# A change to a kernel

A Trainium2 kernel in Tile. Each change is traced through the code before it is run; then its result is given, and at the end why.

## The inputs

From the reference program:

~~~python
D_MODEL = 1024
BATCH = 1
SEQ = 1024
DEPTH = 1
CHUNK = 64
N_META = 16
Q_BLOCK = 128
SB_HEADS = 8
SB_HEAD_DIM = 64
SB_WIDTH = SB_HEADS * SB_HEAD_DIM
SB_SCALE = SB_HEAD_DIM ** -0.5
HG_HEADS = 4
HG_KEY_DIM = 128
HG_VAL_DIM = 128
HG_KEY_WIDTH = HG_HEADS * HG_KEY_DIM
HG_VAL_WIDTH = HG_HEADS * HG_VAL_DIM
HG_SCALE = HG_KEY_DIM ** -0.5
N_BRANCH = 2
SPLIT_SIZES = (SB_WIDTH, SB_WIDTH, SB_WIDTH, SB_WIDTH,
               HG_KEY_WIDTH, HG_KEY_WIDTH, HG_VAL_WIDTH, HG_VAL_WIDTH,
               D_MODEL, D_MODEL)
IN_COLS = sum(SPLIT_SIZES)
EPS = 1e-6
kernel_name = "hybrid_stickbreak_hgrn2_block"
_drawn_inputs = setup_inputs
def setup_inputs(seed: int = 0) -> dict:
    key = jax.random.key(seed)
    ks = jax.random.split(key, 10)
    f32 = jnp.float32
    x = jax.random.normal(ks[0], (BATCH, SEQ, D_MODEL), f32)
    meta = jax.random.normal(ks[1], (N_META, D_MODEL), f32)
    norm_g = 1.0 + 0.02 * jax.random.normal(ks[2], (DEPTH, D_MODEL), f32)
    w_in = jax.random.normal(ks[3], (DEPTH, D_MODEL, IN_COLS), f32) * D_MODEL ** -0.5
    w_sb_out = jax.random.normal(ks[4], (DEPTH, SB_WIDTH, D_MODEL), f32) * SB_WIDTH ** -0.5
    w_hg_out = jax.random.normal(ks[5], (DEPTH, HG_VAL_WIDTH, D_MODEL), f32) * HG_VAL_WIDTH ** -0.5
    w_out = jax.random.normal(ks[6], (DEPTH, D_MODEL, D_MODEL), f32) * D_MODEL ** -0.5
    hg_norm_g = 1.0 + 0.02 * jax.random.normal(ks[7], (DEPTH, HG_VAL_WIDTH), f32)
    hg_lb_logits = 0.1 * jax.random.normal(ks[8], (DEPTH + 1, HG_KEY_WIDTH), f32)
    final_norm_g = 1.0 + 0.02 * jax.random.normal(ks[9], (D_MODEL,), f32)
    return {"x": x, "meta": meta, "norm_g": norm_g, "w_in": w_in, "w_sb_out": w_sb_out,
            "w_hg_out": w_hg_out, "w_out": w_out, "hg_norm_g": hg_norm_g,
            "hg_lb_logits": hg_lb_logits, "final_norm_g": final_norm_g}
def setup_inputs(seed=0):
    import zlib
    import numpy as np
    out = dict(_drawn_inputs(seed))
    spreads = {}
    factors = {'meta': 4.542,
     'norm_g': 5.076,
     'hg_norm_g': 8.0,
     'hg_lb_logits': 8.0,
     'final_norm_g': 2.851}
    for name, (base, spread) in spreads.items():
        noise = np.random.default_rng([zlib.crc32(name.encode()), seed]).standard_normal(out[name].shape)
        drawn = base * np.exp(spread * noise) if base else spread * noise
        out[name] = __import__('jax').numpy.asarray(drawn.astype(out[name].dtype))
    for name, factor in factors.items():
        out[name] = (out[name] * factor).astype(out[name].dtype)
    return out
~~~

## The kernel

This version passes the check below. Parts that the changes do not touch are left out, as marked.

~~~python
from contextlib import ExitStack
import concourse.bass as bass
import concourse.tile as tile
from concourse import mybir
from concourse.masks import make_identity
from concourse._compat import with_exitstack
F32 = mybir.dt.float32
F32R = mybir.dt.float32r
U8 = mybir.dt.uint8
AF = mybir.ActivationFunctionType
ALU = mybir.AluOpType
PSUM = bass.MemoryType.PSUM
P = 128
D = 1024
NC = D // P
SEQ = 1024
NM = 16
L = SEQ + NM
NB = SEQ // P
EPS = 1e-6
LEAD_A = 4000.0
LEAD_B = 2000.0
FRONT = 0.6
HP = 200
SH = 2
SL = 2
CUT = 8
HT = 512
NSLOT = 7
SB_SCALE = 64 ** -0.5
HG_SCALE = 128 ** -0.5
C_Q, C_K, C_V, C_SG, C_HQ, C_HF, C_HI, C_HG, C_GS, C_GH = (
    0, 512, 1024, 1536, 2048, 2560, 3072, 3584, 4096, 5120)
REAL = [(NM, 512), (NM + 512, 512)]
FULL = [(0, 348), (348, 346), (694, 346)]
QUART = [(0, 256), (256, 256), (512, 256), (768, 272)]
N_GS = 6
WS = 456
FILL = (2, 1, 1, 2)
@with_exitstack
def block_kernel(ctx: ExitStack, tc: tile.TileContext, x, meta, norm_g, w_in, w_sb_out,
                 w_hg_out, w_out, hg_norm_g, hg_lb_logits, final_norm_g, out):
    nc = tc.nc
    V, S, G, T = nc.vector, nc.scalar, nc.gpsimd, nc.tensor
    base = ctx.enter_context(tc.tile_pool(name="sb", bufs=1))
    psum = ctx.enter_context(tc.tile_pool(name="ps", bufs=1, space=PSUM))
    dram = ctx.enter_context(tc.tile_pool(name="dr", bufs=1, space=bass.MemoryType.DRAM))
    uid = [0]
    def nm(s):
        uid[0] += 1
        return f"{s}_{uid[0]}"
    BUFS = {"wr": 2, "wh": 2, "wl": 2, "stk": 6, "q": 2, "ab": 4, "v": 4, "pt": 2, "wt": 2, "y": 4, "ve": 2,
            "s4": 5, "st": 3, "sg": 3, "xb": 9, "sq": 2,  "pw": NSLOT, "su": 2, "co": 2, "ch": 1, "x11": 1}
    PB = {"acc": 3, "z": 2, "tr": 2, "av": 1}
    HOME = ("ident", "mhalf", "lbl", "hgg", "s4", "uh", "ul", "wr", "wh", "wl", "sg", "ones", "lb", "lbd", "omlb")
    here = [base]
    def sb(tag, shape, dt=F32):
        p = base if tag in HOME else here[-1]
        return p.tile(shape, dt, tag=tag, name=nm(tag), bufs=BUFS.get(tag, 1))
    def ps(tag):
        return psum.tile([P, 512], F32, tag=tag, name=nm(tag), bufs=PB[tag])
    def kept(name, shape, dt=F32):
        return dram.tile(shape, dt, tag=name, name=nm(name))
    def phase(name):
        return tc.tile_pool(name=name, bufs=1, reuse_waits="tile")
    ident = sb("ident", [P, P])
# ... lines 67 to 69 left out
    S.activation(sb("s4", [P, 8]), mhalf, AF.Square)
    def rsqrt_mean(ss, n, width):
        r = sb("s4", [P, 8])
        G.tensor_scalar(r[:, :width], ss, 1.0 / n, EPS, op0=ALU.mult, op1=ALU.add)
        G.tensor_tensor(r[:, :width], r[:, :width], mhalf[:, :width], op=ALU.pow)
        return r
    half_rows = []
    def fetch_w(src, col, chunks):
        if chunks > NC // 2:
            raw = sb("wr", [P, NC, P])
        else:
            if not half_rows:
                t = sb("wl", [P, 2, NC // 2, P])
                half_rows.extend((t[:, 0], t[:, 1]))
            half_rows.reverse()
            raw = half_rows[0]
        nc.sync.dma_start(raw[:, :chunks], src[:, col:col + P].rearrange("(c p) n -> p c n", p=P))
        return raw
    def load_w(src, col, chunks, raw=None, tags=("wh", "wl"), eng=G):
        if raw is None:
            raw = fetch_w(src, col, chunks)
# ... lines 91 to 110 left out
    SUM = {}
# ... lines 112 to 122 left out
    FIRST = [C_HI + P * h for h in range(4)]
# ... lines 124 to 140 left out
    def stats(b):
        v = blk[b]
        rows, ss, r = v["rows"], sb("s4", [P, 8]), sb("s4", [P, 8])
        sq = sb("sq", [P, D + 1], mybir.dt.bfloat16)
        S.activation(sq[:rows], eps_x[b][:rows], AF.Square, scale=D ** -0.5, accum_out=ss[:rows, 0:1])
        v["ss"], v["r"] = ss, r
    def root(b):
        v = blk[b]
        rows, ss, r = v["rows"], v["ss"], v["r"]
        G.tensor_tensor(r[:rows, 0:1], ss[:rows, 0:1], mhalf[:rows, 0:1], op=ALU.pow)
    def scaled(b):
        v = blk[b]
        rows, xs = v["rows"], xbs[b]
        for cs in ((slice(0, 512), slice(512, D)) if b < 2 else (slice(0, D),)):
            V.scalar_tensor_tensor(xs[:rows, cs], xs[:rows, cs], v["r"][:rows, 0:1], gbc[:rows, cs],
                                   op0=ALU.mult, op1=ALU.mult)
    def turned(b, c4):
        v = blk[b]
        rows = v["rows"]
        tp = ps(("tr", "z")[b % 2]).rearrange("p (c n) -> p c n", c=4)
        for c in range(4):
            T.transpose(tp[:, c, :rows], xbs[b][:rows, (c4 * 4 + c) * P:(c4 * 4 + c + 1) * P], ident[:rows, :rows])
        v["tp", c4] = tp[:, :, :rows]
    def part_of(b, c4):
        v = blk[b]
        return slice(c4 * 4, c4 * 4 + 4), slice(v["t0"], v["t0"] + v["rows"])
    def high_part(b, c4):
        cs, tt = part_of(b, c4)
        S.activation(uh[:, cs, tt], blk[b]["tp", c4], AF.Copy)
    def low_part(b, c4):
        cs, tt = part_of(b, c4)
        V.tensor_tensor(ul[:, cs, tt], blk[b]["tp", c4], uh[:, cs, tt].bitcast(F32), op=ALU.subtract)
    def whole(b, c4):
        v = blk[b]
        v["x"] = xbs[b].rearrange("p (c n) -> p c n", c=NC)
        S.activation(v["x"][:, c4 * 4:c4 * 4 + 4, :v["rows"]], v["tp", c4], AF.Copy)
    FURTHER = {}
    def further(b):
        lo, hi = (NM if b == 0 else 0), blk[b + 4]["rows"]
# ... lines 180 to 183 left out
        V.tensor_tensor(x11, x12, x11, op=ALU.subtract)
        V.tensor_tensor(x12, x22, x12, op=ALU.subtract)
        V.tensor_tensor(x22, x22, x11, op=ALU.subtract)
        V.tensor_tensor(x21, x21, x22, op=ALU.subtract)
# ... lines 188 to 190 left out
    def group(src, col, chunks, pieces, operand, evac, begin=None, after=(), w=None, fetch=None):
        return dict(src=src, col=col, chunks=chunks, pieces=pieces, operand=operand, evac=evac, begin=begin,
                    after=list(after), w=w, fetch=fetch)
    def u_operand(c, t0, n):
        return uh[:, c, t0:t0 + n], ul[:, c, t0:t0 + n]
    def proj(col, pieces, evac, begin=None, after=()):
        return group(w_in[0], col, NC, pieces, u_operand, evac, begin, after)
    def ensure(g):
        if "quanta" not in g and g["w"] is None:
            if g["fetch"]:
                g["fetch"]()
            g["w"] = load_w(g["src"], g["col"], g["chunks"])
    def piece_quanta(g, t0, n, first):
# ... lines 204 to 206 left out
            def emit():
                if k0 == 0:
                    first()
                    box["acc"] = ps("acc")
                acc = box["acc"][:, :n]
                h, lo = g["w"]
                for k in range(k0, k1):
                    c, part = divmod(k, 3)
                    a = (h, h, lo)[part][:, c]
                    b = g["operand"](c, t0, n)[(0, 1, 0)[part]]
                    T.matmul(acc, a, b, start=(k == 0), stop=(k == total - 1))
                if k1 == total:
                    g["evac"](acc, t0, n)
            return (max(n, 256) * (k1 - k0) / 2.4, emit)
        return [quantum(k, k + 3) for k in range(0, total, 3)]
    def stream(groups, nxt=None):
        q, pend = [], []
        for i, g in enumerate(groups):
            if "quanta" in g:
                q, pend = q + pend + g["quanta"], []
                continue
            follow = groups[i + 1] if i + 1 < len(groups) else nxt
            def first(g=g, follow=follow, state=[]):
                if not state:
                    state.append(1)
                    ensure(g)
                    if g["begin"]:
                        g["begin"]()
                    if follow is not None:
                        ensure(follow)
            qs = []
            for t0, n in g["pieces"]:
                qs += piece_quanta(g, t0, n, first)
            late, pend = pend, g["after"]
            for k, x in enumerate(late):
                qs.insert(4 + 3 * k, x)
            q += qs
        return q + pend
    def emit_all(q):
        for _, fn in q:
            fn()
    fillq = []
    done = [0.0, 0.0]
    def interleave(steps, lead=0.0):
        for _, fill in steps:
            fillq.extend(fill)
        for main, fill in steps:
            base = done[1]
            done[1] += sum(w for w, _ in fill)
            total = sum(w for w, _ in main)
            span = done[1] - base
            m = 0.0
            for w, fn in main:
                fn()
                m += w
                target = base + span * m / total + lead
                while fillq and done[0] < target:
                    fw, ff = fillq.pop(0)
                    ff()
                    done[0] += fw
    def keep_raw(to):
        def ev(acc, t0, n):
            c = sb("sg", [P, 512])
            S.activation(c[:, :n], acc, AF.Copy)
            nc.scalar.dma_start(to[:, t0:t0 + n], c[:, :n])
        return ev
# ... lines 273 to 277 left out
    def high_w(i):
        raw = raws[i]
        h, lo = (w3[:, 0], w3[:, 1]) if i == 2 else (sb("wh", [P, NC, P], F32R), sb("wl", [P, NC, P], F32R))
        first_w[i] = h, lo
        for c in range(0, NC, SH):
            S.activation(h[:, c:c + SH], raw[:, c:c + SH], AF.Copy)
    def low_w(i, c):
        h, lo = first_w[i]
        cs = slice(c * SL, c * SL + SL)
        V.tensor_tensor(lo[:, cs], raws[i][:, cs], h[:, cs].bitcast(F32), op=ALU.subtract)
        if c == 3 and i == 0:
            raws.append(fetch_w(w_in[0], FIRST[2], NC))
    def piece(g, k):
        t0, n = QUART[k]
        acc = formed[g, k] = ps("acc")[:, :n]
        h, lo = first_w[g]
        for part in range(3):
            for c in range(NC):
                T.matmul(acc, (h, h, lo)[part][:, c], (uh, ul, uh)[part][:, c, t0:t0 + n], start=(part == c == 0),
                         stop=(part == 2 and c == NC - 1))
    def kept_piece(g, k):
        raw_out[g](formed[g, k], *QUART[k])
    def further_high(b, k):
        src, h, low, ts = FURTHER[b, k]
        V.tensor_copy(h[:, :, ts], src)
    def further_high_s(b, k):
        src, h, low, ts = FURTHER[b, k]
        formed["high"] = S.activation(h[:, :, ts], src, AF.Copy)
    def further_low(b, k):
        src, h, low, ts = FURTHER[b, k]
        formed["low"] = V.tensor_tensor(low[:, :, ts], src, h[:, :, ts].bitcast(F32), op=ALU.subtract)
    STEPS = dict(S=stats, r=root, D=scaled, T=turned, H=high_part, L=low_part, R=whole, w=high_w, v=low_w, P=piece, E=kept_piece, X=further,
                 Y=further_high, y=further_high_s, Z=further_low)
# ... lines 311 to 337 left out
    def out_q(p, hf, c):
        cs = slice(hf * HT, (hf + 1) * HT)
        h, lo = sb("ch", [P, HT], F32R), sb("cl", [P, HT], F32R)
        S.activation(h, c, AF.Copy, scale=SB_SCALE)
        V.scalar_tensor_tensor(lo, c, SB_SCALE, h.bitcast(F32), op0=ALU.mult, op1=ALU.subtract)
        nc.scalar.dma_start(kept_q[p][:, 0, cs], h.bitcast(F32))
        nc.scalar.dma_start(kept_q[p][:, 1, cs], lo.bitcast(F32))
    def out_silu(to, scale):
        def fn(p, hf, c):
            sg = sb("ch", [P, HT])
            S.activation(sg, c, AF.Sigmoid)
            V.scalar_tensor_tensor(c, c, scale, sg, op0=ALU.mult, op1=ALU.mult)
            nc.scalar.dma_start(to[p][:, hf * HT:(hf + 1) * HT], c)
        return fn
    def out_gate(gcol):
        def fn(p, hf, c):
            S.activation(c, c, AF.Sigmoid)
            nc.scalar.dma_start(gates[gcol, p][:, hf * HT:(hf + 1) * HT], c)
        return fn
# ... lines 357 to 361 left out
    def ured(c0, t0):
        return uh[:, c0:c0 + 4, t0:t0 + HT], ul[:, c0:c0 + 4, t0:t0 + HT]
    U11, U21, U22 = ured(0, NM), ured(4, NM), ured(4, NM + HT)
    ORDER = [("w11", U11), ("s2", SUM[2]), ("s1", SUM[1]), ("s3", SUM[3]), ("w12", U21), ("s4", U22), ("w22", SUM[4])]
# ... lines 366 to 396 left out
        _, p, fin = twins[i]
# ... lines 398 to 433 left out
    t = sb("wt", [P, 2, 2, 512], F32R)
    V.memset(t[:, :, :, 0:P].bitcast(F32), 0.0)
    wt_last = [t[:, k] for k in range(2)]
    t = sb("wt", [P, 2, 2, 512], F32R)
    wt_full = [t[:, k] for k in range(2)]
    n_full = [0]
    t = sb("wtm", [P, 2, 256], F32R)
    V.memset(t.bitcast(F32), 0.0)
    wt_meta = [t[:, k] for k in range(2)]
    t = sb("vm", [P, 2, 2, P], F32R)
# ... lines 444 to 449 left out
    def pair_groups(p):
        st = {}
        def bk():
            st["k"] = [sb("stk", [P, L], F32R) for _ in range(2)]
            st["y"] = sb("y", [P, SEQ])
            nc.sync.dma_start(st["y"], kept_sg[p])
        def bv():
            st["vt"] = sb("pt", [P, L + 1])
            st["dv"] = sb("pt", [P, L + 1])
            st["ve"] = sb("ve", [P, NB])
            V.memset(st["vt"][:, 0:1], 0.0)
        def ek(acc, t0, n):
            for hh in range(2):
                r0, r1 = hh * 64, 64 - hh * 64
                kst = st["k"][hh]
                src = acc[r0:r0 + 64]
                hi = kst[r0:r0 + 64, t0:t0 + n]
                S.activation(hi, src, AF.Copy)
                V.tensor_tensor(kst[r1:r1 + 64, t0:t0 + n], src, hi.bitcast(F32), op=ALU.subtract)
        def ev(acc, t0, n):
            vt = st["vt"]
            S.activation(vt[:, t0 + 1:t0 + n + 1], acc, AF.Copy)
            V.tensor_tensor(st["dv"][:, t0:t0 + n], vt[:, t0:t0 + n], acc, op=ALU.subtract)
            if t0 + n == L:
                G.tensor_copy(st["ve"], vt[:, NM + P:NM + P + (NB - 1) * P + 1:P])
        def v_blocks(b4):
            def emit():
                if b4 == 0:
                    st["v"] = [sb("v", [P, NB, P], F32R) for _ in range(2)]
                tp = ps("tr").rearrange("p (b n) -> p b n", b=4)
                for b in range(4):
                    t0 = NM + (b4 * 4 + b) * P
                    T.transpose(tp[:, b], st["dv"][:, t0:t0 + P], ident)
                for hh in range(2):
                    src = tp[:, :, hh * 64:hh * 64 + 64]
                    hi = st["v"][hh][:, b4 * 4:b4 * 4 + 4, 0:64]
                    S.activation(hi, src, AF.Copy)
                    V.tensor_tensor(st["v"][hh][:, b4 * 4:b4 * 4 + 4, 64:128], src, hi.bitcast(F32), op=ALU.subtract)
            return (440.0, emit)
        def v_meta_block():
            vm = v_meta[p % 2]
            st["vm"] = vm
            tp = ps("tr")
            T.transpose(tp[:NM, 0:P], st["dv"][:, 0:NM], ident)
            for r0 in (0, 32):
                src = tp[:NM, 0:P].rearrange("p (h n) -> p h n", h=2)
                S.activation(vm[r0:r0 + NM, :, 0:64], src, AF.Copy)
                V.tensor_tensor(vm[r0:r0 + NM, :, 64:128], src, vm[0:NM, :, 0:64].bitcast(F32), op=ALU.subtract)
        after_v = [v_blocks(0), v_blocks(1), (110.0, v_meta_block)]
        return st, [proj(C_V + P * p, FULL, ev, bv, after_v), proj(C_K + P * p, FULL, ek, bk)]
    def queries(i, hf):
        p, hh = divmod(i, 2)
        t = sb("q", [P, 2, HT], F32R)
        for r in range(2):
            nc.sync.dma_start(t[r * 64:r * 64 + 64].bitcast(F32), kept_q[p][hh * 64:hh * 64 + 64, :, hf * HT:(hf + 1) * HT])
        pairs[p][0]["q", hh, hf] = t
    class Unit:
        def __init__(self, st, hh, g, k):
            self.st, self.hh, self.g, self.k = st, hh, g, k
            self.w = [None, None]
# ... lines 510 to 514 left out
            def place(qi):
                if g > 1:
                    return sb("ab", [P, L])[:, :ns[qi]]
                if qi == 0:
                    room["t"] = sb("ab", [P, L])
                o = 0 if qi == 0 else ns[0]
                return room["t"][:, o:o + ns[qi]]
# ... lines 522 to 547 left out
        def values(self):
# ... lines 549 to 552 left out
            def meta_t():
                tp = ps("tr")
                for qi in range(2):
                    T.transpose(tp[:NM, qi * P:(qi + 1) * P], self.w[qi][:, 0:NM], ident)
                wm = wt_meta[k]
                with tc.high_priority(offset=HP):
                    S.activation(wm[0:NM], tp[:NM, :256], AF.Copy)
                    V.tensor_tensor(wm[32:32 + NM], tp[:NM, :256], wm[0:NM].bitcast(F32), op=ALU.subtract)
            def bank_t(gg):
                def emit():
                    tp = ps("tr")
                    if gg < g:
                        cols = [(j, qi, (j * 2 + qi) * P) for qi in range(2) for j in range(2)]
                        if st is pairs[3][0] and "full" not in st:
                            st["full"] = [sb("v", [P, 2, 512], F32R) for _ in range(2)]
                        wt, lo, where = st.get("full", wt_full)[n_full[0] % 2], 0, (0, 256)
                        n_full[0] += 1
                    else:
                        cols = [(0, 0, 2 * P), (1, 1, P), (0, 1, 3 * P)]
                        wt, lo, where = wt_last[k], P, (256, 0)
                    for j, qi, c in cols:
                        s0 = NM + (2 * gg + j) * P
                        T.transpose(tp[:, c:c + P], self.w[qi][:, s0:s0 + P], ident)
                    with tc.high_priority(offset=HP):
                        S.activation(wt[:, 0, lo:], tp[:, lo:], AF.Copy)
                        V.tensor_tensor(wt[:, 1, lo:], tp[:, lo:], wt[:, 0, lo:].bitcast(F32), op=ALU.subtract)
                    wts[gg] = (wt, where)
                return (440.0, emit)
            def bank_av(gg):
                def emit():
                    if gg == g:
                        self.av = ps("av")[:, :256]
                    wt, where = wts[gg]
                    for part in range(2):
                        for j in range(2):
                            T.matmul(self.av, st["v"][hh][:, 2 * gg + j], wt[:, part, where[j]:where[j] + 256],
                                     start=(gg == g and part == 0 and j == 0), stop=False)
                    if gg == 0:
                        T.matmul(self.av, st["vm"][:, hh], wt_meta[k], start=False, stop=True)
                        av = self.av
                        tmp = sb("sg", [P, 256])
                        S.activation(tmp[0:64], av[64:128], AF.Copy)
                        V.tensor_tensor(tmp[r0:r0 + 64], av[0:64], tmp[0:64], op=ALU.add)
                        for qi in range(2):
                            b = 2 * g + qi
                            y = st["y"][r0:r0 + 64, P * b:P * (b + 1)]
                            V.scalar_tensor_tensor(y, tmp[r0:r0 + 64, qi * P:(qi + 1) * P], st["ve"][r0:r0 + 64, b:b + 1], y,
                                                   op0=ALU.add, op1=ALU.mult)
                return (440.0 + 110.0 * (gg == 0), emit)
            q.append(bank_t(g))
            if g > 0:
                q.append(bank_t(g - 1))
            q.append((220.0, meta_t))
            for gg in range(g, -1, -1):
                q.append(bank_av(gg))
                if gg > 1:
                    q.append(bank_t(gg - 2))
            return q
    def zip_quanta(a, b):
        out, j = [], 0
        for i, x in enumerate(a):
            out.append(x)
            while j < len(b) and (j + 1) * len(a) * FRONT <= (i + 1) * len(b):
                out.append(b[j])
                j += 1
        return out + b[j:]
    lb = sb("lb", [P, 4])
    lbd = sb("lbd", [P, 4])
    omlb = sb("omlb", [P, 4])
    with tc.issue_after(formed["low"].ins):
        V.tensor_tensor(lbd, lbl[:, 0], lbl[:, 1], op=ALU.subtract)
    with tc.issue_after(formed["high"].ins):
        S.activation(lb, lbd, AF.Sigmoid)
        S.activation(omlb, lbd, AF.Sigmoid, scale=-1.0)
    masks, anchor = {}, []
    def make_mask(h):
        if h == 16:
# ... lines 630 to 638 left out
            for c in range(4):
                G.tensor_copy(d32[32 * c:32 * c + 32], ident[32 * c:32 * c + 32, 32 * c:32 * c + 32])
            masks["diagonal"] = d32
            o32 = sb("o32", [P, 32])
            G.memset(o32, 1.0)
            masks["ones"] = o32
            return
        m = P // (4 * h)
        m32 = sb("sg", [P, m, 3, h])
        G.memset(m32, 1.0)
        G.affine_select(out=m32, in_=m32, pattern=[[-4 * h, m], [-h, 3], [0, h]], compare_op=ALU.is_ge, fill=0.0,
                        base=0, channel_multiplier=1)
        G.affine_select(out=m32, in_=m32, pattern=[[4 * h, m], [h, 3], [0, h]], compare_op=ALU.is_ge, fill=0.0,
                        base=h - 1, channel_multiplier=-1)
        m8 = sb(f"mask{h}", [P, m // 4, 3 * h], U8)
        for c in range(4):
            G.tensor_copy(m8[32 * c:32 * c + 32],
                          m32[32 * c:32 * c + 32, c * m // 4:(c + 1) * m // 4].rearrange("p m j h -> p m (j h)"))
        masks[h] = m8
    MASKS = (1, 4, 16)
    def mask_after(h):
        with tc.issue_after(anchor[-1].ins):
            make_mask(h)
    def head_groups(hd):
        st = {}
        def bf():
            st["f"], st["k"] = sb("stk", [P, L]), sb("stk", [P, L])
            st["it"] = sb("pt", [P, L])
            nc.sync.dma_start(st["it"], kept_i[hd])
            st["qe"] = sb("wt", [P, 2, SEQ])
            st["q"] = st["qe"][:, 0]
            nc.sync.dma_start(st["q"], kept_hq[hd])
        def ef(acc, t0, n):
            f, kk = st["f"][:, t0:t0 + n], st["k"][:, t0:t0 + n]
            S.activation(kk, acc, AF.Sigmoid, scale=-1.0)
            S.activation(f, acc, AF.Sigmoid)
            G.tensor_scalar(f, f, omlb[:, hd:hd + 1], lb[:, hd:hd + 1], op0=ALU.mult, op1=ALU.add)
            G.tensor_scalar(kk, kk, omlb[:, hd:hd + 1], None, op0=ALU.mult)
        def i_blocks(b4):
            def emit():
                if b4 == 0:
                    st["i"] = sb("v", [P, NB, P])
                tp = ps("tr").rearrange("p (b n) -> p b n", b=4)
                for b in range(4):
                    t0 = NM + (b4 * 4 + b) * P
                    T.transpose(tp[:, b], st["it"][:, t0:t0 + P], ident)
                S.activation(st["i"][:, b4 * 4:b4 * 4 + 4], tp, AF.Copy)
            return (440.0, emit)
        def i_meta():
            st["im"] = st["it"][:, NM:NM + P]
            tp = ps("tr")
            T.transpose(tp[:NM, 0:P], st["it"][:, 0:NM], ident)
            V.tensor_copy(st["im"][:NM], tp[:NM, 0:P])
        after = [i_blocks(0), i_blocks(1), (110.0, i_meta)]
        if hd == 0:
            st["late"], after = after, []
        if hd >= len(kept_f):
            return st, [proj(C_HF + P * hd, FULL, ef, bf, after)]
        def kept_gates():
            bf()
            nc.sync.dma_start(st["f"], kept_f[hd])
            for t0 in range(0, L, L // 2):
                ef(st["f"][:, t0:t0 + L // 2], t0, L // 2)
        return st, [dict(quanta=[(0.0, kept_gates)] + after)]
    def recurrence(hd, st, ytag):
        q = []
        v = {"off": 0, "fo": 0}
        def keys_of(bb, c, n):
            return st["k"][:, NM + bb * P + c:NM + bb * P + c + n]
        def diagonal():
            v["at"], v["dg"] = sb("ab", [P, NB, P]), sb("dg", [P, NB, 32])
            at, dg = v["at"], v["dg"]
            V.tensor_tensor(at, st["k"][:, NM:].rearrange("p (b n) -> p b n", b=NB),
                            st["q"].rearrange("p (b n) -> p b n", b=NB), op=ALU.mult)
            V.tensor_tensor(st["q"], st["q"], st["f"][:, NM:], op=ALU.mult)
            v["cur"], v["fl"] = st["f"], sb("ab", [P, L])
            extend(1)
        def factors(h):
            o = v["off"] + (NM // h if h <= 16 else 0)
            return v["cur"][:, o:o + SEQ // h]
        def extend(h):
            m = SEQ // (4 * h)
            f4 = factors(h).rearrange("p (m j) -> p m j", j=4)
            q4, e4 = (st["qe"][:, k].rearrange("p (m j h) -> p m j h", j=4, h=h) for k in range(2))
            V.tensor_tensor(e4[:, :, 2:4, :], q4[:, :, 2:4, :], f4[:, :, 1:3].unsqueeze(3).to_broadcast([P, m, 2, h]),
                            op=ALU.mult)
            V.tensor_tensor(e4[:, :, 1, :], e4[:, :, 3, :], f4[:, :, 1:2].to_broadcast([P, m, h]), op=ALU.mult)
        def quads(h):
            def emit():
                m = 32 // (4 * h)
                if h == 1:
                    z = ps("z")[:, :256].rearrange("p (b n) -> p b n", b=NB)
                    for c in range(0, P, 32):
                        T.matmul(z[c:c + 32], masks["ones"], v["at"][:, :, c:c + 32], start=True, stop=True)
                    zd = z
                z = ps("z")[:, :384].rearrange("p (b k m n) -> p b k m n", b=NB, k=2, m=m)
                for bb in range(NB):
                    for c in range(0, P, 32):
                        rhs = st["qe"][:, :, bb * P + c:bb * P + c + 32].rearrange("p k (m n) -> p k m n", m=m)[:, :, :, h:]
                        T.matmul(z[c:c + 32, bb], keys_of(bb, c, 32), rhs, start=True, stop=True)
                update(h)
                update(2 * h)
                if h < 4:
                    extend(4 * h)
                if h == 1:
                    V.tensor_tensor(v["dg"], zd, masks["diagonal"].unsqueeze(1).to_broadcast([P, NB, 32]), op=ALU.mult)
                    G.memset(v["at"], 0.0)
                dst = v["dg"].rearrange("p b (m n) -> p b m n", m=m)
                mask = masks[h].unsqueeze(1)
                for d, k, lo, n in ((1, 0, 0, 3), (2, 1, 1, 2), (3, 1, 0, 1)):
                    V.copy_predicated(dst[:, :, :, d * h:], mask[:, :, :, :n * h].to_broadcast([P, NB, m, n * h]),
                                      z[:, :, k, :, lo * h:(lo + n) * h])
            return ({1: 6000.0, 4: 4500.0}[h], emit)
        def sixteens():
            z = ps("z")[:, :128].rearrange("p (b n) -> p b n", b=NB)
            for bb in range(NB):
                for c in range(0, P, 32):
                    T.matmul(z[c:c + 32, bb], keys_of(bb, c, 32), st["q"][:, bb * P + c + 16:bb * P + c + 32],
                             start=True, stop=True)
            update(16)
            V.copy_predicated(v["dg"][:, :, 16:], masks[16].unsqueeze(1).to_broadcast([P, NB, 16]), z)
            for c in range(0, P, 32):
                S.activation(v["at"][c:c + 32, :, c:c + 32], v["dg"][c:c + 32], AF.Copy)
        def halves(h):
            def emit():
                z = ps("z")[:, :NB // 2 * h].rearrange("p (b n) -> p b n", b=NB // 2)
                for bb in range(NB):
                    for c in range(0, P, 2 * h):
                        o = c + bb % 2 * h
                        T.matmul(z[o:o + h, bb // 2], keys_of(bb, c, h), st["q"][:, bb * P + c + h:bb * P + c + 2 * h],
                                 start=True, stop=True)
                update(h)
                at = v["at"].rearrange("p (b two) n -> p b two n", two=2)
                for c in range(0, P, 2 * h):
                    for odd in range(2):
                        o = c + odd * h
                        S.activation(at[c:c + h, :, odd, c + h:c + 2 * h], z[o:o + h], AF.Copy)
            return (1600.0, emit)
        def update(h):
# ... lines 778 to 781 left out
            else:
                ks, nk, fs, skip = kk[:, NM:L], SEQ // (2 * h), factors(h), 0
            fs = fs.rearrange("p (m two) -> p m two", two=2)
            kv = ks.rearrange("p (m two h) -> p m two h", two=2, h=h)[:, :, 0, :]
            V.tensor_tensor(kv, kv, fs[:, :, 1:2].to_broadcast([P, nk, h]), op=ALU.mult)
            nq = SEQ // (2 * h)
            qv = qt.rearrange("p (m two h) -> p m two h", two=2, h=h)[:, :, 1, :]
            V.tensor_tensor(qv, qv, fs[:, skip:, 0:1].to_broadcast([P, nq, h]), op=ALU.mult)
            nx = v["fl"][:, v["fo"]:v["fo"] + nk]
            V.tensor_tensor(nx, fs[:, :, 0], fs[:, :, 1], op=ALU.mult)
            v["cur"], v["off"] = v["fl"], v["fo"]
            v["fo"] += nk
        q += [(2500.0, diagonal), quads(1), quads(4), (2600.0, sixteens), halves(32), halves(64)]
        def keys(b4):
            def emit():
                if b4 == 0:
                    v["kt"] = sb("v", [P, NB, P])
                tp = ps("tr").rearrange("p (b n) -> p b n", b=4)
                for b in range(4):
                    bb = b4 * 4 + b - 1
                    if bb < 0:
                        T.transpose(tp[:NM, b], st["k"][:, 0:NM], ident)
                    else:
                        T.transpose(tp[:, b], st["k"][:, NM + bb * P:NM + (bb + 1) * P], ident)
                if b4 == 0:
                    V.tensor_copy(v["kt"][:NM, 7], tp[:NM, 0])
                    S.activation(v["kt"][:, 0:3], tp[:, 1:4], AF.Copy)
                else:
                    S.activation(v["kt"][:, 3:7], tp, AF.Copy)
            return (440.0, emit)
        def states(b4):
            def emit():
                if b4 == 0:
                    v["s"] = sb("stk", [P, NB, P])
                d = ps("av").rearrange("p (b n) -> p b n", b=4)
                for b in range(4):
                    bb = b4 * 4 + b - 1
                    if bb < 0:
                        T.matmul(d[:, b], v["kt"][:NM, 7], st["im"][:NM], start=True, stop=True)
                    else:
                        T.matmul(d[:, b], v["kt"][:, bb], st["i"][:, bb], start=True, stop=True)
                s = v["s"]
                for b in range(4):
                    bb = b4 * 4 + b
                    if bb == 0:
                        V.tensor_copy(s[:, 0], d[:, 0])
                    else:
                        fc = v["fl"][:, v["off"] + bb - 1:v["off"] + bb]
                        V.scalar_tensor_tensor(s[:, bb], s[:, bb - 1], fc, d[:, b], op0=ALU.mult, op1=ALU.add)
            return (900.0 if b4 else 200.0, emit)
        def outputs(b4):
            def emit():
                if b4 == 0:
                    v["o"] = sb("ab", [P, NB, P])
                    v["ss"] = sb("s4", [P, 8])
                z = ps("z").rearrange("p (b n) -> p b n", b=4)
                with tc.manual_schedule(engines={mybir.EngineType.PE}):
                    for b in range(4):
                        bb = b4 * 4 + b
                        T.matmul(z[:, b], v["at"][:, bb], st["i"][:, bb], start=True, stop=False)
                        T.matmul(z[:, b], st["q"][:, bb * P:(bb + 1) * P], v["s"][:, bb], start=False, stop=True)
                o = v["o"][:, b4 * 4:b4 * 4 + 4]
                V.tensor_copy(o, z)
                for b in range(4):
                    bb = b4 * 4 + b
                    sq = sb("sg", [P, P])
                    S.activation(sq, v["o"][:, bb], AF.Square, accum_out=v["ss"][:, bb:bb + 1])
                if b4 == 1:
                    r = rsqrt_mean(v["ss"], P, 8)
                    V.tensor_tensor(v["o"], v["o"], r.unsqueeze(2).to_broadcast([P, NB, P]), op=ALU.mult)
            return (1000.0, emit)
        q += [keys(0), keys(1), states(0), states(1), outputs(0), outputs(1)]
        def tail(b4):
            def emit():
                if b4 == 0:
                    v["y"] = sb(ytag, [P, SEQ])
                    yhg.append(v["y"])
                tp = ps("tr")
                for b in range(4):
                    T.transpose(tp[:, b * P:(b + 1) * P], v["o"][:, b4 * 4 + b], ident)
                S.activation(v["y"][:, b4 * 512:(b4 + 1) * 512], tp, AF.Copy, scale=hgg[:, hd:hd + 1])
            return (440.0, emit)
        return q, [tail(0), tail(1)]
    def gate_group(gcol, e):
        def eg(acc, t0, n):
            sg = sb("sg", [P, 512])
            S.activation(sg, acc, AF.Sigmoid)
            nc.scalar.dma_start(gates[gcol, e][:, t0 - NM:t0 - NM + n], sg)
        return proj(gcol + P * e, REAL, eg)
    def branch_group(e, w, ys, gcol, finish, begin=None):
        box = {}
        def fetch():
            if e % 2 and gcol == C_GS:
                g = sb("q", [P, SEQ])
                nc.sync.dma_start(g, gates[gcol, e])
                box["g"] = [g[:, :512], g[:, 512:]]
            else:
                box["g"] = [sb("sg", [P, 512]) for _ in range(2)]
                for hf in range(2):
                    nc.sync.dma_start(box["g"][hf], gates[gcol, e][:, hf * 512:(hf + 1) * 512])
        def operand(c, t0, n):
            return ys[c][0][:, t0:t0 + n], ys[c][1][:, t0:t0 + n]
        def ev(acc, t0, n):
            finish(acc, box["g"][t0 // 512], slice(t0, t0 + n))
        return group(w[0], P * e, 4, [(0, 512), (512, 512)], operand, ev, begin, fetch=fetch)
    def two(tags):
        if len(tags) == 1:
            t = sb(tags[0], [P, 2, SEQ], F32R)
            return [t[:, 0], t[:, 1]]
        return [sb(t, [P, SEQ], F32R) for t in tags]
    def split(y, tags):
        d = two(tags)
        S.activation(d[0], y, AF.Copy)
        V.tensor_tensor(d[1], y, d[0].bitcast(F32), op=ALU.subtract)
        return d
    yhg = []
    pairs = [pair_groups(p) for p in range(4)]
    heads = [head_groups(h) for h in range(4)]
    TM = [("y", "y", "pt", "pt"), ("ab", "ab", "stk", "stk")]
    M = [[None, None] for _ in range(4)]
    ysplit = []
    def merged(e, t):
        return M[t][e // 4][:, e % 4]
    def sb_groups(e):
        def begin():
            if e % 4 == 0:
                for t in range(4):
                    M[t][e // 4] = sb(TM[e // 4][t], [P, 4, 2 * P])
        def finish(acc, sg, cs):
            for t in range(cs.start // 256, cs.stop // 256):
                w = slice(256 * t - cs.start, 256 * t - cs.start + 256)
                V.tensor_tensor(merged(e, t), acc[:, w], sg[:, w], op=ALU.mult)
        return branch_group(e, w_sb_out, ysplit, C_GS, finish, begin)
    def split_all():
        for p, t in enumerate((("stk", "stk"), ("wt",), ("y", "stk"), ("y", "v"))):
            ysplit.append(split(pairs[p][0]["y"], t))
    sbg = [sb_groups(e) for e in range(8)]
    units = []
    for p in range(4):
# ... lines 921 to 923 left out
    def both(us, what):
        parts = [getattr(u, what)() for u in us]
        if what == "values" and len(parts) == 2:
            a, b = parts
            return a[:1] + b[:1] + a[1:3] + b[1:2] + a[3:] + b[2:]
        return [x for part in parts for x in part]
    def ahead(i):
        if i % 3 != 1 and i < len(units):
            queries(i // 3, 1 if i % 3 == 0 else 0)
    queries(0, 1)
    emit_all(stream(pairs[0][1], pairs[1][1][0]))
    late_q = stream(pairs[1][1][:1], pairs[1][1][1])
    emit_all(late_q[:CUT])
    emit_all(zip_quanta(late_q[CUT:], both(units[0], "scores")))
    rest = [gate_group(C_GS, e) for e in range(N_GS, 8)] + [gate_group(C_GH, e) for e in range(8)]
    share = FILL
    side, k0 = [], 0
    for p in range(4):
        own = ([pairs[1][1][1]], pairs[2][1], pairs[3][1], heads[0][1])[p]
        some = rest[k0:k0 + share[p]]
        k0 += share[p]
        side.append(own[:1] + some[1:2] + own[1:] + some[:1] + some[2:])
    rest = rest[k0:]
    steps = []
    for p in range(4):
        main = []
        for i in range(6 * p, 6 * p + 6):
            main.append((0.0, lambda i=i: ahead(i + 2)))
            nxt = both(units[i + 1], "scores") if i + 1 < len(units) else []
            main += zip_quanta(both(units[i], "values"), nxt)
            if 7 <= i < 7 + len(MASKS):
                main.append((0.0, lambda h=MASKS[i - 7]: mask_after(h)))
        steps.append((main, stream(side[p], side[p + 1][0] if p < 3 else heads[1][1][0])))
    main0, tail0 = recurrence(0, heads[0][0], "q")
    main0[3:3] = heads[0][0]["late"]
    for at, quantum in zip((-1,), main0):
        steps[3][0].insert(at, quantum)
    main0 = main0[1:]
    interleave(steps, LEAD_A)
    def hg_gate(h):
        def emit():
            y = yhg[h]
            g = sb("q", [P, SEQ])
            nc.sync.dma_start(g, kept_hg[h])
            V.tensor_tensor(y, y, g, op=ALU.mult)
        return (0.0, emit)
    tail = []
    for h in range(4):
        main, t = recurrence(h, heads[h][0], (None, "ab", "v", "ab")[h]) if h else (main0, tail0)
        main = main[:2] + tail + main[2:]
        tail = t + [hg_gate(h)]
        n = (0, 1, 2, 1)[h]
        some, rest = rest[:n], rest[n:]
        if h < 3:
            fill = stream(heads[h + 1][1] + some, heads[h + 2][1][0] if h < 2 else (rest + sbg)[0])
        else:
            fill = stream(some, sbg[0]) + [(0.0, split_all)] + stream(sbg[:2], sbg[2])
        interleave([(main, fill)], LEAD_B)
    while fillq:
        fillq.pop(0)[1]()
    emit_all(stream(sbg[2:4], sbg[4]) + tail)
    BH, BL = sb("uh", [P, 4, 4, HT], F32R), sb("ul", [P, 4, 4, HT], F32R)
    def out_rows(c):
        rows = []
        for k in range(2):
            r = sb("wr", [P, D])
            nc.sync.dma_start(r, w_out[0, (c + 4 * k) * P:(c + 4 * k + 1) * P, :])
            rows += [r[:, 0:HT], r[:, HT:D]]
        return rows
    def put(i, h, lo, src):
        S.activation(h, src, AF.Copy)
        V.tensor_tensor(lo, src, h.bitcast(F32), op=ALU.subtract)
    def direct(c):
        w11, w12, w21, w22 = orows.pop(0)
        for i, w in enumerate((w11, w21, w22)):
            put(i, BH[:, i, c], BL[:, i, c], w)
        V.tensor_tensor(w12, w12, w11, op=ALU.subtract)
        put(3, BH[:, 3, c], BL[:, 3, c], w12)
    WT = {}
    def by_two(tags):
        if len(tags) == 1:
            t = sb(tags[0], [P, 4, HT], F32R)
            return [t[:, c] for c in range(4)]
        if len(tags) == 3:
            t = sb(tags[0], [P, 2, HT], F32R)
            return [t[:, 0], t[:, 1]] + [sb(t, [P, HT], F32R) for t in tags[1:]]
        ts = [sb(t, [P, 2, HT], F32R) for t in tags]
        return [ts[c // 2][:, c % 2] for c in range(4)]
    def summed(c):
        if c == 0:
            for k, (hi, lo) in {2: (("wt",), ("stk", "stk")), 3: (("y", "y"), ("stk", "ab")),
                                4: (("wl", "wtm", "vm"), ("q", "q"))}.items():
                WT[k] = (by_two(hi), by_two(lo))
        w11, w12, w21, w22 = orows.pop(0)
        V.tensor_tensor(w11, w12, w11, op=ALU.subtract)
        V.tensor_tensor(w12, w22, w12, op=ALU.subtract)
        V.tensor_tensor(w22, w22, w11, op=ALU.subtract)
        V.tensor_tensor(w21, w21, w22, op=ALU.subtract)
        for k, w in ((2, w22), (3, w12), (4, w21)):
            put(k, WT[k][0][c], WT[k][1][c], w)
    ysplit2 = []
    orows = [out_rows(0)]
    for e in range(4, 8):
        direct(e - 4)
        orows.append(out_rows((e + 1) % 4))
        if e == 6:
            for p, t in enumerate((("wt",), ("stk", "v"), ("v", "ab"), ("v", "v"))):
                ysplit2.append(split(yhg[p], t))
        if e < 7:
            emit_all(stream([sbg[e]], sbg[e + 1]))
    def hg_groups(e):
        def finish(acc, sg, cs):
            V.tensor_tensor(sg, acc, sg, op=ALU.mult)
            for t in range(cs.start // 256, cs.stop // 256):
                w = slice(256 * t - cs.start, 256 * t - cs.start + 256)
                V.tensor_tensor(merged(e, t), merged(e, t), sg[:, w], op=ALU.add)
        return branch_group(e, w_hg_out, ysplit2, C_GH, finish)
    hgs = [hg_groups(e) for e in range(8)]
    emit_all(stream(sbg[7:], hgs[0]))
    for e in range(8):
        if e % 2 == 0:
            summed(e // 2)
            if e < 6:
                orows.append(out_rows(e // 2 + 1))
        emit_all(stream([hgs[e]], hgs[e + 1] if e < 7 else None))
    fgb = sb("stk", [P, D])
    nc.scalar.dma_start(fgb, final_norm_g.partition_broadcast(P))
    us = [sb("sg", [P, HT]) for _ in range(3)]
    sums = [sb(t, [P, 2, 4, P]) for t in ("wh", "wh")]
    pws = [sb("v", [P, 2, 4, P], F32R) for _ in range(4)]
    t = sb("wt", [P, 2, 2, 4, P], F32R)
    pws += [t[:, i] for i in range(2)]
    def wb(i):
        return [BH[:, i, c] for c in range(4)], [BL[:, i, c] for c in range(4)]
    OUT = [("w11", wb(0)), ("s2", WT[2]), ("s1", wb(3)), ("s3", WT[3]), ("w12", wb(1)), ("s4", wb(2)), ("w22", WT[4])]
    XT = [("wr", "wr"), ("ab", "y"), ("wr", "wr"), ("ab", "y")]
    blocks = [dict() for _ in range(4)]
    POOLED = (3, 5)
    def prep_out(k):
        i, j = divmod(k, 7)
        d = blocks[i]
        if j == 0:
            a11, a21 = (M[i][0][:, :, n * P:(n + 1) * P] for n in range(2))
            a12, a22 = (M[i][1][:, :, n * P:(n + 1) * P] for n in range(2))
            d.update(w11=a11, w12=a12, w22=a22, s1=sums[0][:, 0], s2=sums[0][:, 1], s3=sums[1][:, 0], s4=sums[1][:, 1])
            d["x"] = [sb(t, [P, D]) for t in XT[i]]
            d["ss"] = [sb("s4", [P, 8]) for _ in range(2)]
            for n in range(2):
                b = 2 * i + n
                nc.sync.dma_start(d["x"][n], x[0, b * P:(b + 1) * P, :])
        if j == 1:
            V.tensor_tensor(d["s1"], a21_of(i), d["w22"], op=ALU.add)
            V.tensor_tensor(d["s2"], d["s1"], d["w11"], op=ALU.subtract)
            V.tensor_tensor(d["s3"], d["w11"], a21_of(i), op=ALU.subtract)
            V.tensor_tensor(d["s4"], d["w12"], d["s2"], op=ALU.subtract)
        src, t = d[OUT[j][0]], pws[k % len(pws)]
        S.activation(t[:, 0], src, AF.Copy)
        (V, G)[j in POOLED].tensor_tensor(t[:, 1], src, t[:, 0].bitcast(F32), op=ALU.subtract)
    def a21_of(i):
        return M[i][0][:, :, P:2 * P]
    def partial(d, n, a, b=None):
        ss = d["ss"][n]
        if b is None:
            G.tensor_scalar(ss[:, 3:4], ss[:, a:a + 1], EPS, None, op0=ALU.add)
        else:
            G.tensor_scalar(ss[:, 3:4], ss[:, a:a + 1], ss[:, b:b + 1], EPS, op0=ALU.add, op1=ALU.add)
    def root(d, n, last):
        ss = d["ss"][n]
        G.tensor_scalar(ss[:, 4:5], ss[:, last:last + 1], ss[:, 3:4], None, op0=ALU.add)
        G.tensor_tensor(ss[:, 5:6], ss[:, 4:5], mhalf[:, 0:1], op=ALU.pow)
    def ready(i, n):
        xb, ss = blocks[i]["x"][n], blocks[i]["ss"][n]
        b = 2 * i + n
        for hf, cs in enumerate((slice(0, 512), slice(512, 1024))):
            V.scalar_tensor_tensor(xb[:, cs], xb[:, cs], ss[:, 5:6], fgb[:, cs], op0=ALU.mult, op1=ALU.mult)
            (nc.sync, nc.scalar)[hf].dma_start(out[0, b * P:(b + 1) * P, cs], xb[:, cs])
    def closing(d):
        b, r = NB - 1, d["ss"][1][:, 5:6]
        for hf in range(2):
            S.activation(d["f1"][hf], d["f1"][hf], AF.Copy, scale=d["ss"][0][:, 5:6])
            nc.sync.dma_start(out[0, (b - 1) * P:b * P, hf * HT:(hf + 1) * HT], d["f1"][hf])
        V.tensor_scalar(us[0], us[0], r, None, op0=ALU.mult)
        S.activation(us[1], us[1], AF.Copy, scale=r)
        nc.sync.dma_start(out[0, b * P:, HT:], us[0])
        nc.scalar.dma_start(out[0, b * P:, :HT], us[1])
    def product_out(k):
        i, j = divmod(k, 7)
        d = blocks[i]
        key, (bh, bl) = OUT[j]
        t = pws[k % len(pws)]
        acc = ps(("acc", "z", "tr", "acc", "z", "tr", "acc")[j])
        accs = [acc] if k < 27 else [acc[:, :HT // 2], ps("z")[:, :HT // 2]]
        for n, a in enumerate(accs):
            for c in range(4):
                for part in range(3):
# ... lines 1119 to 1123 left out
        lo, hi = slice(0, HT), slice(HT, D)
        def add(dst, src, eng=V):
            eng.tensor_tensor(dst, src, dst, op=ALU.add)
        def square(n, w, col):
            S.activation(ps("av")[:, :w.stop - w.start], d["x"][n][:, w], AF.Square, scale=D ** -0.5,
                         accum_out=d["ss"][n][:, col:col + 1])
# ... lines 1130 to 1186 left out
_INS = ["x", "meta", "norm_g", "w_in", "w_sb_out", "w_hg_out", "w_out", "hg_norm_g", "hg_lb_logits", "final_norm_g"]
def kernel(**inputs):
# ... lines 1189 to 1193 left out
    for name in _INS:
        a = _np.ascontiguousarray(inputs[name])
        arrays[f"in_{name}"] = a
        args.append(nc.dram_tensor(f"in_{name}", a.shape, mybir.dt.from_np(a.dtype), kind="ExternalInput").ap())
    o = nc.dram_tensor("out_0", (1, SEQ, D), F32, kind="ExternalOutput").ap()
# ... lines 1199 to 1203 left out
~~~

## The check

Each version is built for the chip and then run in the instruction-level simulator with its race detector on. The run must end, and the outputs must be finite and agree with the reference within bounds. A version can fail by a data race, a semaphore race, a deadlock, NaN or inf, wrong values, a read of memory that it has not written, or a refusal by the build. The simulator fills memory that was never written with NaN and refuses most reads of bytes that still belong to an earlier tile. Tile gives a tile its slot at its first write; tiles of one tag take their slots in the order in which the code first writes them, while other ready work may be reordered; a deadlock over slots is found when the kernel is built.

## Change 1, to the kernel above

~~~diff
--- before.py
+++ after.py
@@ -655,6 +655,7 @@
             G.tensor_copy(m8[32 * c:32 * c + 32],
                           m32[32 * c:32 * c + 32, c * m // 4:(c + 1) * m // 4].rearrange("p m j h -> p m (j h)"))
         masks[h] = m8
+    last_state = []
     MASKS = (1, 4, 16)
     def mask_after(h):
         with tc.issue_after(anchor[-1].ins):
@@ -827,7 +828,7 @@
                         V.tensor_copy(s[:, 0], d[:, 0])
                     else:
                         fc = v["fl"][:, v["off"] + bb - 1:v["off"] + bb]
-                        V.scalar_tensor_tensor(s[:, bb], s[:, bb - 1], fc, d[:, b], op0=ALU.mult, op1=ALU.add)
+                        last_state.append(V.scalar_tensor_tensor(s[:, bb], s[:, bb - 1], fc, d[:, b], op0=ALU.mult, op1=ALU.add))
             return (900.0 if b4 else 200.0, emit)
         def outputs(b4):
             def emit():
@@ -841,14 +842,13 @@
                         T.matmul(z[:, b], v["at"][:, bb], st["i"][:, bb], start=True, stop=False)
                         T.matmul(z[:, b], st["q"][:, bb * P:(bb + 1) * P], v["s"][:, bb], start=False, stop=True)
                 o = v["o"][:, b4 * 4:b4 * 4 + 4]
-                V.tensor_copy(o, z)
+                S.activation(o, z, AF.Copy)
                 for b in range(4):
                     bb = b4 * 4 + b
                     sq = sb("sg", [P, P])
                     S.activation(sq, v["o"][:, bb], AF.Square, accum_out=v["ss"][:, bb:bb + 1])
                 if b4 == 1:
-                    r = rsqrt_mean(v["ss"], P, 8)
-                    V.tensor_tensor(v["o"], v["o"], r.unsqueeze(2).to_broadcast([P, NB, P]), op=ALU.mult)
+                    v["r"] = rsqrt_mean(v["ss"], P, 8)
             return (1000.0, emit)
         q += [keys(0), keys(1), states(0), states(1), outputs(0), outputs(1)]
         def tail(b4):
@@ -858,7 +858,9 @@
                     yhg.append(v["y"])
                 tp = ps("tr")
                 for b in range(4):
-                    T.transpose(tp[:, b * P:(b + 1) * P], v["o"][:, b4 * 4 + b], ident)
+                    o, bb = v["o"], b4 * 4 + b
+                    S.activation(o[:, bb], o[:, bb], AF.Copy, scale=v["r"][:, bb:bb + 1])
+                    T.transpose(tp[:, b * P:(b + 1) * P], o[:, bb], ident)
                 S.activation(v["y"][:, b4 * 512:(b4 + 1) * 512], tp, AF.Copy, scale=hgg[:, hd:hd + 1])
             return (440.0, emit)
         return q, [tail(0), tail(1)]
@@ -997,7 +999,8 @@
         w11, w12, w21, w22 = orows.pop(0)
         for i, w in enumerate((w11, w21, w22)):
             put(i, BH[:, i, c], BL[:, i, c], w)
-        V.tensor_tensor(w12, w12, w11, op=ALU.subtract)
+        with tc.issue_after(last_state[-1].ins):
+            V.tensor_tensor(w12, w12, w11, op=ALU.subtract)
         put(3, BH[:, 3, c], BL[:, 3, c], w12)
     WT = {}
     def by_two(tags):
@@ -1012,7 +1015,7 @@
     def summed(c):
         if c == 0:
             for k, (hi, lo) in {2: (("wt",), ("stk", "stk")), 3: (("y", "y"), ("stk", "ab")),
-                                4: (("wl", "wtm", "vm"), ("q", "q"))}.items():
+                                4: (("wl", "wtm", "vm"), ("q", "v"))}.items():
                 WT[k] = (by_two(hi), by_two(lo))
         w11, w12, w21, w22 = orows.pop(0)
         V.tensor_tensor(w11, w12, w11, op=ALU.subtract)
@@ -1027,7 +1030,7 @@
         direct(e - 4)
         orows.append(out_rows((e + 1) % 4))
         if e == 6:
-            for p, t in enumerate((("wt",), ("stk", "v"), ("v", "ab"), ("v", "v"))):
+            for p, t in enumerate((("wt",), ("stk", "v"), ("v", "ab"), ("q", "v"))):
                 ysplit2.append(split(yhg[p], t))
         if e < 7:
             emit_all(stream([sbg[e]], sbg[e + 1]))
@@ -1050,7 +1053,7 @@
     nc.scalar.dma_start(fgb, final_norm_g.partition_broadcast(P))
     us = [sb("sg", [P, HT]) for _ in range(3)]
     sums = [sb(t, [P, 2, 4, P]) for t in ("wh", "wh")]
-    pws = [sb("v", [P, 2, 4, P], F32R) for _ in range(4)]
+    pws = [sb(t, [P, 2, 4, P], F32R) for t in ("v", "v", "v", "q")]
     t = sb("wt", [P, 2, 2, 4, P], F32R)
     pws += [t[:, i] for i in range(2)]
     def wb(i):
~~~

### Trace

**Step 1. Hunks in order.**
- `last_state = []`: a Python list in `block_kernel`, set before `recurrence` and `direct` are defined.
- `states`: the return value of `V.scalar_tensor_tensor` is appended to the list. Its operands are unchanged.
- `outputs`: the copy from PSUM `z` to `o` moves from V to S. The normalising multiply is removed, and `v["r"]` keeps an "s4" tile.
- `tail`: S scales `o[:, bb]` in place by `v["r"][:, bb:bb + 1]`, then T transposes it.
- `direct`: the `w12` subtraction gets an `issue_after` on the last state instruction.
- Tags: the second low tile of `WT[4]` goes from "q" to "v". The high part of `ysplit2[3]` goes from "v" to "q". The fourth `pws` tile goes from "v" to "q".

**Step 2. The S copy out of PSUM.** `z` is a [128, 4, 128] fp32 view of one bank and `o` is `v["o"][:, b4*4:b4*4+4]`, the same shape. ScalarE may read PSUM in any dtype and write SBUF, and the Trainium skill lists exactly that access for it. Could the Square read `o` before the copy has landed? Both access the tile `v["o"]`, and Tile derives the dependency from tile accesses, so the semaphore is generated. The bank goes back after the S read instead of the V read. The next user of a "z" slot is ordered by the slot's release.

**Step 3. Is `v["r"]` complete, and alive at `tail`?** `outputs(0)` writes `ss` columns 0 to 3 and `outputs(1)` columns 4 to 7, through `accum_out=v["ss"][:, bb:bb + 1]`. `rsqrt_mean(v["ss"], P, 8)` therefore reads eight written columns and writes eight. `tail(0)` and `tail(1)` of head h are placed by `main[:2] + tail + main[2:]`, that is, after head h+1's `diagonal` and `quads(1)`. That head's `ss` and `r` come later, in its `outputs`. So "s4", with 5 slots, holds `r_h` while no newer pair has been written. For head 3 the tail is in `emit_all(stream(sbg[2:4], sbg[4]) + tail)`, before any `d["ss"]`. The longer life costs no slot.

**Step 4. Are the scaling values the same?** The old line multiplied `v["o"]` [query, block, value] by `r.unsqueeze(2)`, so element (p, bb, n) got r[p, bb]. The new line gives `o[:, bb]` the per-partition scale `r[:, bb]`. First trip: b4=0, b=0 gives bb=0. Middle: b4=0, b=3 gives 3. Last: b4=1, b=3 gives 7. Each block is scaled once, because the two tails cover 0..3 and 4..7. Can the scaling corrupt the sum of squares? The Squares are earlier accesses of the same tile, and `r` itself derives from them through `ss`. AF.Copy with a [P,1] scale is the form of `scale=hgg[:, hd:hd + 1]` in the same function, and ACTIVATE computes func(scale·in + bias) in fp32. An exact elementwise in-place operand overlaps only itself.

**Step 5. Does head 0 differ?** `main0, tail0 = recurrence(0, ...)` is split up, with `diagonal` placed in `steps[3]` and the rest run later. `tail0` uses the same `v` dictionary, and `outputs(1)` of `main0` is emitted in the h=0 `interleave`, before `tail0` in h=1. `v["r"]` exists.

**Step 6. `issue_after(last_state[-1].ins)`.** The wrapped instruction is on V and so is the anchor, so the NoSync edge is on one engine. `direct(0)` runs after all four `recurrence` interleaves and the `fillq` drain, so the list holds 7 entries per head and its last is head 3's block 7. Can the edge close a cycle? That would need the state instruction to depend on something released by `w12`, a "wr" slot. The state needs "av" PSUM, `v["fl"]`, `v["kt"]` and `v["i"]`, all written earlier in the code. `out_rows` tiles come after it. The edge points forward. Other uses take `.ins` from a V result too (`formed["low"].ins`), so the attribute is there.

**Step 7. Sizes of the retagged tiles.** "q" tiles are [P, 2, HT] or [P, SEQ], 4096 bytes per partition. "v" tiles [P, NB, P], [P, 2, 512] and [P, 2, 4, P] are 4096 as well. No tag grows.

**Step 8. The "q" tag, 2 slots, late order of first writes.** Slot A holds `yhg[0]` from `tail0` until the split for p=0. Slot B turns over: the e=3 gate, then `hg_gate(3)`, then the e=5 gate, released by `sbg[5]`. At e == 6 the new order is the high part of `ysplit2[3]`, then the e=7 gate (fetched by `stream([sbg[6]], sbg[7])`), then `WT[4]`'s first low tile in `summed(0)`, then `pws[3]`.
- `ysplit2[3][0]`: B is free after `sbg[5]`.
- Gate e=7: A is free once p=0 has been split. Does that split hang on `sbg[7]`? Its "wt" tile can use head 3's `qe` slot, while `ysplit[1]` holds the other. No.
- `WT[4]` low 0: A after `sbg[7]` finishes, and that is emitted before `summed(0)`.
- `pws[3]`: B after `hgs[7]` has read `ysplit2[3]`.
Each tile waits only for earlier code.

**Step 9. The "v" tag, 4 slots.** Before the split they hold `ysplit[3][1]` (until `sbg[7]`), `yhg[2]`, and head 3's `i` and `kt`. New first writes: p=1 low, p=2 high, p=3 low, `WT[4]` low 1 (at `summed(2)`), then three `pws`.
- p=1 low and p=2 high take the slots of `i` and `kt`.
- p=3 low takes `yhg[2]`'s slot, free after the p=2 split. That split's low part needs an "ab" slot. Two are M tiles and two are `yhg[1]` and `yhg[3]`, and `yhg[1]` goes free in the p=1 split. p=1 high needs "stk": M has 2, `ysplit[0]` has 2, `ysplit[2]` has 1, so the sixth is left.
- `WT[4]` low 1 takes `ysplit[3][1]`'s slot after `sbg[7]`.
- Three `pws` take the three `ysplit2` slots after `hgs[7]`, and `WT[4]` keeps the fourth to the end.
Four live at most, no cycle. Previously the p=3 low part needed the slot held until `sbg[7]`; now it does not.

**Step 10. Index use of the new tags.** `by_two(("q", "v"))` has length 2, so it falls to the last line, giving `ts[c // 2][:, c % 2]`: c=0,1 from "q", c=2,3 from "v". `put` writes every c in `summed(0..3)` before `product_out` reads. `two(("q", "v"))` gives [P, SEQ] each, as `operand` expects. `pws` stays six long, so `k % len(pws)` is unaltered.

**Step 11. Left-out lines.** The bodies of `scores`, `update`, `product` and lines 1130 to 1186 are partly unseen; any "q" or "v" tile made there cannot be counted.

**Step 12. Weighing.** No printed line yields a race, a missing write or a slot cycle. The riskiest new access is `ysplit2[3][0]` in "q" ahead of the e=7 gate, closed by `split(yhg[p], t)` for p=0 freeing the slot of `yhg[0]` with no dependence on `sbg[7]`. The forecast is that the version passes.

Verdict before the run: it passes the check (chance of passing: 87 in 100).

### Result

The version passed the check. It also gave the right result on a Trainium2 chip.

## Why change 1 passed

A near version deadlocked:

~~~text
DeadlockException: Deadlock detected!
Tile wr_1287_8664 (needed by I-8668, InstDMACopy from kernel.py::1081) is waiting for a slot of tag 'wr' of pool 'sb' (bufs=2); all of that tag's slots are held by wr_1266_8463, wr_1267_8464.
Tile v_1264_8461 (needed by I-8479, InstActivation from kernel.py::1088) is waiting for a slot of tag 'v' of pool 'rest' (bufs=4); all of that tag's slots are held by v_1211_8072, v_1261_8458, v_1262_8459, v_1263_8460.
Tile y_1303_8814 (needed by I-8818, InstDMACopy from kernel.py::1081) is waiting for a slot of tag 'y' of pool 'rest' (bufs=4); all of that tag's slots are held by y_1116_7497, y_1203_8064, y_1204_8065, y_1273_8520.
[cut]
~~~

From that version to this one (the hunks that bear on the fault; 10 others are left out):

~~~diff
--- before.py
+++ after.py
@@ -1055,9 +1050,9 @@
                 orows.append(out_rows(e // 2 + 1))
         emit_all(stream([hgs[e]], hgs[e + 1] if e < 7 else None))
-    fgb = sb("ab", [P, D])
+    fgb = sb("stk", [P, D])
     nc.scalar.dma_start(fgb, final_norm_g.partition_broadcast(P))
     us = [sb("sg", [P, HT]) for _ in range(3)]
     sums = [sb(t, [P, 2, 4, P]) for t in ("wh", "wh")]
-    pws = [sb("v", [P, 2, 4, P], F32R) for _ in range(4)]
+    pws = [sb(t, [P, 2, 4, P], F32R) for t in ("v", "v", "v", "q")]
     t = sb("wt", [P, 2, 2, 4, P], F32R)
     pws += [t[:, i] for i in range(2)]
~~~

The tightest spot is the `"v"` tag at the end of the kernel. `4: (("wl", "wtm", "vm"), ("q", "v"))` puts the second low tile of `WT[4]` in `"v"`, and `("w22", WT[4])` in `OUT` makes every one of the four output blocks read it, so it keeps one of four slots to the end.

The printed hunk leaves that placement alone, and the names in the message agree with it: `v_1211` comes eight names after `y_1203`, as the `"v"` tile of `WT[4]` comes eight tiles after the first `"y"` tile of `WT[3]` in `summed(0)`. But the near version allocates `pws = [sb("v", [P, 2, 4, P], F32R) for _ in range(4)]`: five live tiles for four slots. Its message fits. `v_1264_8461` waits at I-8479, an InstActivation, while `v_1211_8072` and `v_1261_8458`, `v_1262_8459`, `v_1263_8460` hold the slots: by their names the `WT[4]` tile and the first three `pws`, which run on to the waiting fourth. The fourth `pws` is first used at k=3, in block 0, so the `WT[4]` tile cannot be released before it. The waits on `wr` and `y` at InstDMACopy are likely the later blocks' `d["x"]` loads behind the stalled block 0.

The line `pws = [sb(t, [P, 2, 4, P], F32R) for t in ("v", "v", "v", "q")]` gives 1+3 tiles in four `"v"` slots, and 1+1 in the two `"q"` slots. The `fgb` line, also changed, concerns `"ab"` and `"stk"`, which the printed part of the message does not name. The rule, that a tag's live tiles may not exceed its `bufs`, comes from the code's `BUFS` and the message.

The trace in hindsight. The forecast was right. Step 9 decided it: three `pws` beside the `WT[4]` tile that stays to the end, four in `"v"`; step 8 supplies the `"q"` side with `pws[3]` after `hgs[7]`. Step 6 has one slip of name: the tile that the states read is `st["i"]`, not `v["i"]`; its conclusion stands. Step 12 named `ysplit2[3][0]` as the riskiest access, while the near run broke on the fourth `pws` in `"v"`, a count step 9 had already closed. The result settles step 11's doubt about unseen `"q"` or `"v"` tiles as far as this build goes, and step 6's question of a cycle through `issue_after`. The correct chip result is reported separately from the simulator pass.

To carry over. When a change moves tiles between tags, count per tag the tiles live together in the last phase, including one that every later block still reads, against that tag's `bufs`.
